# A change to a kernel

A Trainium2 kernel in raw Bass. Each change is traced through the code before it is run; then its result is given, and at the end why.

## The inputs

From the reference program:

~~~python
D_MODEL = 1024
BATCH = 1
SEQ = 2048
DEPTH = 1
DEC_BATCH = 8
DEC_SEQ = 4
PAST_LEN = 16384
PAGE_SIZE = 128
W_A = D_MODEL // 2
HGRN_EXPAND = 128
H_A = W_A // HGRN_EXPAND
DK = HGRN_EXPAND
DV = W_A // H_A
CHUNK = 32
W_B = D_MODEL // 2
POOL_WINDOWS = (2, 4, 8, 16)
N_POOL_GROUPS = len(POOL_WINDOWS)
G_B = W_B // N_POOL_GROUPS
POOL_BUF = max(POOL_WINDOWS) - 1
D_IN = 4 * W_A + 2 * W_B + 2 * D_MODEL
EPS = 1e-6
kernel_name = 'hgrn2_pool_gated_hybrid_step'
_drawn_inputs = setup_inputs
def setup_inputs(seed: int = 0) -> dict:
    key = jax.random.key(seed)
    ks = jax.random.split(key, 14)
    nrm = lambda k, s: jax.random.normal(k, s, jnp.float32)
    return {
        'x_prompt': nrm(ks[0], (BATCH, SEQ, D_MODEL)),
        'x_sample': nrm(ks[1], (DEC_BATCH, DEC_SEQ, D_MODEL)),
        'state_hgrn': 0.5 * nrm(ks[2], (DEPTH, DEC_BATCH, H_A, DK, DV)),
        'state_pool': nrm(ks[3], (DEPTH, DEC_BATCH, POOL_BUF, W_B)),
        'norm_g': 1.0 + 0.02 * nrm(ks[4], (DEPTH, D_MODEL)),
        'w_in': nrm(ks[5], (DEPTH, D_MODEL, D_IN)) * D_MODEL ** -0.5,
        'lb_logits': 0.1 * nrm(ks[6], (DEPTH + 1, W_A)),
        'hgrn_norm_g': 1.0 + 0.02 * nrm(ks[7], (DEPTH, DV)),
        'w_proj_a': nrm(ks[8], (DEPTH, W_A, D_MODEL)) * W_A ** -0.5,
        'w_pool': nrm(ks[9], (DEPTH, N_POOL_GROUPS, G_B, G_B)) * G_B ** -0.5,
        'pool_scale': 1.0 + 0.1 * nrm(ks[10], (DEPTH, W_B)),
        'w_proj_b': nrm(ks[11], (DEPTH, W_B, D_MODEL)) * W_B ** -0.5,
        'w_out': nrm(ks[12], (DEPTH, D_MODEL, D_MODEL)) * D_MODEL ** -0.5,
        'final_norm_g': 1.0 + 0.02 * nrm(ks[13], (D_MODEL,)),
    }
def setup_inputs(seed=0):
    import zlib
    import numpy as np
    out = dict(_drawn_inputs(seed))
    spreads = {}
    factors = {}
    for name, (base, spread) in spreads.items():
        noise = np.random.default_rng([zlib.crc32(name.encode()), seed]).standard_normal(out[name].shape)
        drawn = base * np.exp(spread * noise) if base else spread * noise
        out[name] = __import__('jax').numpy.asarray(drawn.astype(out[name].dtype))
    for name, factor in factors.items():
        out[name] = (out[name] * factor).astype(out[name].dtype)
    return out
~~~

## The kernel

This version passes the check below. Parts that the changes do not touch are left out, as marked.

~~~python
from contextlib import ExitStack
import numpy as np
import concourse.bass as bass
from concourse import mybir
F32 = mybir.dt.float32
F32R = mybir.dt.float32r
U32 = mybir.dt.uint32
ALU = mybir.AluOpType
ACT = mybir.ActivationFunctionType
P = 128
D = 1024
KD = D // P
SEQ = 2048
NB, NT = 8, 4
SAMPLE = NB * NT
T = 416
TILES = (SEQ + SAMPLE) // T
H = 4
G = 4
CHUNK = 32
NG = 3
PT = T - SAMPLE
BUF = 15
WINDOWS = (2, 4, 8, 16)
EPS = 1e-6
QSCALE = float(P) ** -0.5
RAW = 2
RING = 4
AHEAD = RING - 1
UNITS = [(kind, h) for h in range(H) for kind in "fqig"]
# ... lines 31 to 36 left out
NU = len(UNITS)
SLOT = {u: s for s, u in enumerate(UNITS)}
ACCS = []
for _kind, _i in UNITS:
    ACCS += [("ya", _i), ("yb", _i)] if _kind == "y" else [(_kind, _i)]
NA = len(ACCS)
ACC = {a: n for n, a in enumerate(ACCS)}
NZ = 4
LAST_ACC = [ACC[("yb", i)] if kind == "y" else ACC[(kind, i)] for kind, i in UNITS]
MIX_SLOT = {22: 0, 23: 1, 25: 2, 26: 3}
XSQ_SLOT = {28 + 2 * k: k for k in range(KD)}
XNORM = 46
H_SLOT = {47 + k: k for k in range(KD)}
# ... lines 50 to 63 left out
C_NG, C_GN, C_PS, C_FG, C_LB = 0, 8, 9, 13, 21
C_N = 29
Y_ORDER = [k for _, k in sorted([(4 * h + 13, h) for h in range(H)]
                                + [(s + 0.5, 4 + g) for s, g in MIX_SLOT.items()])]
MASKS = 18
ZEROED = 7
LN_EXP = "natural_log_exp_and_others"
LB_STEPS = 8
PE_WARM = (28, 14)
POOL_OUT = 3
RC_FIRST = G + 1
YNORM = 4
def step_kernel(nc, xT, w_all, consts, w_pool, s_in, buf_in, yT, sp_out, pp_out, ss_out, ps_out):
    with ExitStack() as ctx:
        start = (int(nc.sbuf_base) + 63) // 64 * 64
        top = [start]
        def put(name, shape, dt=F32, at=None, parts=P):
            size = 4 * int(np.prod(shape))
            if at is None:
                at = top[0]
                top[0] += (size + 31) // 32 * 32
            return nc.alloc_sbuf_tensor_at(name, [parts, *shape], dt, offset=at)
        def region(size):
            at = top[0]
            top[0] += (size + 31) // 32 * 32
            return at
        B = 4 * T
# ... lines 91 to 103 left out
        hg = [r1 + i * B for i in range(16)] + [r2 + i * B for i in range(8)] + [own, own + B]
# ... lines 105 to 107 left out
        sf = [buf["sf0"], buf["sf1"]]
        qf = [buf["qf0"], buf["qf1"]]
        kin = [buf["kin0"], buf["kin1"]]
# ... lines 111 to 139 left out
                                                               ("y", r3 + 6 * B))}
        xrs = xsq[0]
        xr_at = region(KD * B)
        xres = put("xres", [KD, T], F32, xr_at)
        s0 = [put(f"s0_{i}", [NB, P], F32, at) for i, at in enumerate((r3 + 4 * 4 * P, xr_at))]
        snew = [put(f"snew{i}", [NB, P], F32, at) for i, at in enumerate((r3 + 4 * B, xr_at + 4 * NB * P))]
        ktm = put("ktm", [4, P])
        vtm = put("vtm", [4, P])
        vms = [put(f"vms{i}", [4, P]) for i in range(2)]
        kj2 = put("kj2", [NG, 2, CHUNK])
        kj3 = put("kj3", [NG, 3, CHUNK])
        kj4 = put("kj4", [NG, 4, CHUNK])
        q4 = [put(f"q4_{i}", [NG, 4, CHUNK]) for i in range(2)]
        dprev = put("dprev", [NG, 4])
        dfirst = put("dfirst", [NG, 4])
        dq = put("dq", [NG, 4])
        dg = put("dg", [NG])
        at_sb = put("at_sb", [T])
        ats = put("ats", [SAMPLE])
        carry = put("carry", [H, P])
        EXT = BUF + T
        ext = put("ext", [G, EXT])
        exts = put("exts", [G, NB, BUF + NT])
        pas = put("pas", [NB, BUF + NT])
        pbs = put("pbs", [NB, BUF + NT])
# ... lines 165 to 172 left out
        ones_r = put("ones_r", [P], F32R)
# ... lines 174 to 180 left out
        Z = [ctx.enter_context(nc.psum_tensor(f"Z{i}", [P, 512], F32)) for i in range(NZ)]
        B4, B5, B6, B7 = [ctx.enter_context(nc.psum_tensor(f"B{i}", [P, 512], F32)) for i in range(4, 8)]
        def sem(name):
            return ctx.enter_context(nc.semaphore(name))
# ... lines 185 to 190 left out
        acc_done, tv_done, tk_done, sc_done = sem("acc_done"), sem("tv_done"), sem("tk_done"), sem("sc_done")
        p_done, o_done, ssq_done, mix_done = sem("p_done"), sem("o_done"), sem("ssq_done"), sem("mix_done")
        xssq_done, yssq_done = sem("xssq_done"), sem("yssq_done")
        whi_made, sq_made, sg_made, sb_made = sem("whi_made"), sem("sq_made"), sem("sg_made"), sem("sb_made")
        logf_made, exp_made, osq_made, rst_made = sem("logf_made"), sem("exp_made"), sem("osq_made"), sem("rst_made")
        xsq_made, xrs_made, hhi_made = sem("xsq_made"), sem("xrs_made"), sem("hhi_made")
        yhi_made, mhi_made, ysq_made, yrs_made = sem("yhi_made"), sem("mhi_made"), sem("ysq_made"), sem("yrs_made")
        yln_made, lbe_made = sem("yln_made"), sem("lbe_made")
        wlo_made, kin_made, b_made, d_made = sem("wlo_made"), sem("kin_made"), sem("b_made"), sem("d_made")
        q_made, s_made, s0_copied, og_made = sem("q_made"), sem("s_made"), sem("s0_copied"), sem("og_made")
        t1_made, ylo_made, rc_used, pooled_made = sem("t1_made"), sem("ylo_made"), sem("rc_used"), sem("pooled_made")
        hist_kept, ybm_made, mul_made, mlo_made = sem("hist_kept"), sem("ybm_made"), sem("mul_made"), sem("mlo_made")
        h32_made, hlo_made, y_made, vms_made = sem("h32_made"), sem("hlo_made"), sem("y_made"), sem("vms_made")
        lb_made, zeroed, ptmp_made = sem("lb_made"), sem("zeroed"), sem("ptmp_made")
        x0_summed, gained = sem("x0_summed"), sem("gained")
        kj_made, dq_made, ktm_made = sem("kj_made"), sem("dq_made"), sem("ktm_made")
        ssplit, xsplit, ysplit = sem("ssplit"), sem("xsplit"), sem("ysplit")
        ssplit_hi, xsplit_hi, ysplit_hi = sem("ssplit_hi"), sem("xsplit_hi"), sem("ysplit_hi")
        k_made, win_made, merged = sem("k_made"), sem("win_made"), sem("merged")
        xacc_made, yacc_made, masks = sem("xacc_made"), sem("yacc_made"), sem("masks")
        y_made_pool = sem("y_made_pool")
        z_read = [sem(f"z_read{i}") for i in range(NZ)]
        b4_read, b5_read = sem("b4_read"), sem("b5_read")
        def first(t):
            return isinstance(t, int) and t == 0
        def nth(t, per, i):
            return t * per + (i + 1)
        def acc_ready(t, kind, i):
            return nth(t, NA, ACC[(kind, i)])
        def z_bank(kind, i):
            return Z[ACC[(kind, i)] % NZ]
        def z_sem(kind, i):
            return z_read[ACC[(kind, i)] % NZ]
        def z_done(t, kind, i):
            return nth(t, NA // NZ, ACC[(kind, i)] // NZ)
        def b4_done(t, use, h):
            return nth(t, len(B4_USES), B4_USES.index((use, h))) + 1
        def b5_done(t, use, h):
            return nth(t, len(B5_USES), B5_USES.index((use, h)))
        def landed(t, n):
            return 16 * (t * (NU // RAW) + n // RAW + 1)
        def s_value(t, last, h, i):
            return t * 4 * H + h * (NG + NB if last else 4) + i + 1
        def p_value(t, last, h, i):
            return t * H + h * (3 if last else 1) + i + 1
        def win_value(t, last, g, level, sample=False):
            before = sum(range(1, g + 1)) * (2 if last else 1)
            return t * 10 + before + (2 * level + sample if last else level) + 1
        def pooled_value(t, last, g):
            return t * G + g + 1
        block = ctx.enter_context(nc.Block())
        @block.sync
        def _(sp):
# ... lines 244 to 251 left out
            def tile(t, last):
                for s in range(NU):
                    n = s + RAW
                    if n < NU or not last:
                        sp.wait_ge(wlo_made, nth(t, NU, s))
                        sp.dma_start(wraw[n % RAW][:], w_all[n % NU]).then_inc(w_landed[n % RAW], 16)
                    if s == 29 and not last:
                        sp.wait_ge(ylo_made, nth(t, 8, 7))
                        sp.dma_start(xin[:], xT[t + 1]).then_inc(xin_landed, 16)
                    if s == 11 and not first(t):
                        y_store(t - 1)
                    if s == 6 and last:
                        sp.wait_ge(ysplit, t)
                        sp.dma_start(s0[0][:], s_in[0]).then_inc(s0_landed[0], 16)
                    if s == 14 and last:
                        sp.wait_ge(y_stored, 16 * (TILES - 1))
                        sp.dma_start(s0[1][:], s_in[1]).then_inc(s0_landed[1], 16)
                    if last and s in (15, 19, 23, 27):
                        h = (s - 15) // 4
                        sp.wait_ge(s_made, s_value(t, last, h, NG + NB - 1))
                        sp.dma_start(ss_out[h], snew[min(h, 1)][:]).then_inc(snew_stored, 16)
                        if h < 2:
                            sp.wait_ge(o_done, nth(t, H, h))
                            sp.dma_start(s0[h][:], s_in[h + 2]).then_inc(s0_landed[h], 16)
                    if s == 32:
                        if last:
                            sp.wait_ge(snew_stored, 16 * H)
                        else:
                            sp.wait_ge(y_stored, t * 16)
                        sp.dma_start(xres[:], xT[t]).then_inc(xres_landed, 16)
                if last:
                    sp.dma_start(sp_out, carry[:]).then_inc(ends_stored, 16)
                    sp.wait_ge(ybm_made, nth(t, G, G - 1))
                    sp.dma_start(pp_out, ext[:, :, PT:PT + BUF]).then_inc(ends_stored, 16)
                    sp.dma_start(ps_out, exts[:, :, :, NT:NT + BUF]).then_inc(ends_stored, 16)
                    parts = [(POOL_OUT, POOL_OUT + 2), (0, 2), (POOL_OUT + 2, KD - 1), (KD - 1, KD), (2, POOL_OUT)]
                    for lo, hi in parts:
                        if hi <= POOL_OUT:
                            sp.wait_ge(y_made_pool, hi)
                        else:
                            sp.wait_ge(y_made, t * KD + hi - POOL_OUT)
                        sp.dma_start(yT[t, :, lo:hi, :], xres[:, lo:hi, :]).then_inc(y_stored, 16)
                    sp.wait_ge(ends_stored, 48)
                    sp.wait_ge(snew_stored, 16 * H)
                    sp.wait_ge(y_stored, 16 * (TILES - 1 + len(parts)))
            def y_store(t):
                sp.wait_ge(y_made, nth(t, KD, KD - 1))
                sp.dma_start(yT[t], xres[:]).then_inc(y_stored, 16)
            tile(0, False)
            with sp.Fori(1, TILES - 1) as t:
                tile(t, False)
            tile(TILES - 1, True)
        @block.tensor
        def _(pe):
            def three(out, parts, k_rhs, first, final):
                (wh, wl), (xh, xl) = parts, k_rhs
                pe.matmul(out, wh, xh, start=first, stop=False)
                pe.matmul(out, wh, xl, start=False, stop=False)
                return pe.matmul(out, wl, xh, start=False, stop=final)
            def small(t, last, s):
                for h in range(H):
                    base = 4 * h
                    if s == base + 12:
                        pe.wait_ge(ssplit, nth(t, H, h))
                        pe.wait_ge(b4_read, b4_done(t, "ssq", h) - 1)
                        sum_squares(B4, "head").then_inc(ssq_done, 1)
                    if s == base + 6:
                        pe.wait_ge(z_sem("i", h), z_done(t, "i", h))
                        pe.wait_ge(b5_read, b5_done(t, "tv", h) - 1)
                        transposes(B5, vt, tv_done, vt)
                    if s == base + 7:
                        pe.wait_ge(kj_made, nth(t, 6 * H, 6 * h + 5))
                        if not h:
                            pe.wait_ge(ybm_made, t * G)
                        elif last:
                            pe.wait_ge(s_made, s_value(t, last, h - 1, NG + 3))
                        else:
                            pe.wait_ge(ktm_made, nth(t, H, h - 1))
                        transposes(B7, kj4[:].rearrange("p g j n -> p (g j n)"), tk_done, e4)
                        pe.wait_ge(q_made, nth(t, 3 * H, 3 * h + 1))
                        pe.wait_ge(k_made, nth(t, 2 * H, 2 * h + 1))
                        pe.wait_ge(b4_read, b4_done(t, "scores", h) - 1)
                        for g in range(NG):
                            c = slice(g * P, (g + 1) * P)
# ... lines 336 to 338 left out
                                     kj3[:, g].rearrange("p j n -> p (j n)"))[j]
                                c = slice(g * P + j * CHUNK, g * P + (j + 1) * CHUNK)
                                pe.matmul(B4[0:j * CHUNK, c], k, q2[h % 2][:, c], start=True, stop=True)
                        pe.matmul(B4[0:SAMPLE, PT:T], e2[:, PT:T], e1[:, PT:T], start=True,
                                  stop=True).then_inc(sc_done, 1)
                    if s == base + 8:
                        pe.wait_ge(ktm_made, nth(t, H, h))
                        pe.wait_ge(b5_read, b5_done(t, "tv", h))
                        if h:
                            pe.wait_ge(s_made, s_value(t, last, h - 1, NG + NB - 1 if last else 3))
                        else:
                            pe.wait_ge(ybm_made, t * G)
                        for g in range(NG):
                            mm = pe.matmul(B6[:, g * P:(g + 1) * P], ktm[:, g, :], vtm[:, g, :], start=True, stop=True)
                        if not last:
                            mm = pe.matmul(B6[:, 3 * P:4 * P], ktm[0:CHUNK, 3, :], vtm[0:CHUNK, 3, :], start=True,
                                           stop=True)
                        mm.then_inc(p_done, 1)
                        if last:
                            pe.wait_ge(vms_made, 2 * h + 1)
# ... lines 359 to 361 left out
                    if s == base + 9 and last:
                        pe.wait_ge(s_made, s_value(t, last, h, NG - 1))
                        pe.wait_ge(vms_made, 2 * h + 2)
                        sample_products(B6, vms[1])
                if s in MIX_SLOT:
                    g = MIX_SLOT[s]
                    pe.wait_ge(pooled_made, pooled_value(t, last, g))
                    if g == 1:
                        pe.wait_ge(ktm_made, nth(t, H, H - 1))
                    if g < 2:
                        pe.wait_ge(s_made, s_value(t, last, H - 1, NG + NB - 1 if last else 3))
                    else:
                        pe.wait_ge(ybm_made, nth(t, G, g - 2))
                    pe.matmul((B6, B7)[g % 2][:, 0:T], wpl[:, g, :], pooled[g % 2][:], start=True,
                              stop=True).then_inc(mix_done, 1)
                if s == XNORM and not last:
                    pe.wait_ge(b4_read, b4_done(t, "xssq", 0) - 1)
                    pe.wait_ge(xsplit, t + 1)
                    sum_squares(B4, "x").then_inc(xssq_done, 1)
                if s == YNORM and not first(t):
                    y_squares(t - 1, False)
            def transposes(bank, src, done, rest):
                for g in range(NG):
                    pe.transpose(bank[:, g * P:(g + 1) * P], src[:, g * P:(g + 1) * P], ident[:])
                pe.transpose(bank[0:SAMPLE, 3 * P:4 * P], rest[:, PT:T], ident[:]).then_inc(done, 1)
            def sample_products(bank, v):
                pe.matmul(bank[:], ktm[0:SAMPLE, 3, :], v[0:SAMPLE], start=True, stop=True).then_inc(p_done, 1)
            def y_squares(t, last):
                pe.wait_ge(ysplit, t + 1)
                pe.wait_ge(b5_read, b5_done(t, "yssq", 0) - 1)
                mm = sum_squares(B5, "y", not last)
                if last:
                    pe.wait_ge(ysq_made, nth(t, KD, KD - 1))
                    mm = pe.matmul(B5[:, 0:T], ones_r[:].bitcast(F32), ysq[(KD - 1) % 2][:], start=False, stop=True)
                mm.then_inc(yssq_done, 1)
            def sum_squares(bank, what, final=True):
                pe.matmul(bank[:, 0:T], ones_r[:], sqh[:], start=True, stop=False)
                return pe.matmul(bank[:, 0:T], ones_r[:], sql[what][:], start=False, stop=final)
            def outputs(t, last, h):
                pe.wait_ge(b4_read, b4_done(t, "scores", h))
                pe.wait_ge(b5_read, b5_done(t, "o", h) - 1)
                for g in range(3):
                    c = slice(g * P, (g + 1) * P)
                    pe.matmul(B5[:, c], vtm[:, g, :], at_sb[:, c], start=(g == 0), stop=False,
                              skip_group_check=True)
                a3 = ats[0:SAMPLE, :] if last else at_sb[0:SAMPLE, PT:T]
                pe.matmul(B5[:, PT:T], vtm[0:SAMPLE, 3, :], a3, start=False, stop=False,
                          skip_group_check=True)
                pe.wait_ge(s_made, s_value(t, last, h, NG - 1))
                pe.wait_ge(s0_copied, nth(t, H, h))
                pe.wait_ge(q_made, nth(t, 3 * H, 3 * h + 2))
                for g in range(NG):
                    pe.matmul(B5[:, g * P:(g + 1) * P], s_all[:, g, :],
                              q4[h % 2][:, g].rearrange("p j n -> p (j n)"), start=False, stop=False,
                              skip_group_check=True)
                if not last:
                    mm = pe.matmul(B5[:, PT:T], s_all[:, 3, :], q2[h % 2][:, PT:T], start=False, stop=True,
                                   skip_group_check=True)
                if last:
                    pe.wait_ge(s0_landed[h % 2], 16 * (h // 2 + 1))
                    for b in range(NB):
                        c = PT + b * NT
                        mm = pe.matmul(B5[:, c:c + NT], s0[h % 2][:, b, :], q2[h % 2][:, c:c + NT],
                                       start=False, stop=(b == NB - 1), skip_group_check=True)
                mm.then_inc(o_done, 1)
            def product(t, s, acc, blocks):
                opened(t, acc)
                out = Z[ACC[acc] % NZ][:, 0:T]
                for i, (k, hi, lo, ready, value) in enumerate(blocks):
                    if ready is not None:
                        pe.wait_ge(ready, value)
                    mm = part(s, out, k, hi, lo, i == 0, i == len(blocks) - 1)
                mm.then_inc(acc_done, 1)
            def opened(t, acc):
                n = ACC[acc]
                pe.wait_ge(z_read[n % NZ], t * (NA // NZ) + n // NZ)
            def part(s, out, k, hi, lo, first, final):
                c = slice(k * P, (k + 1) * P)
                return three(out, (whi[s % RING][:, c], wlo[s % RING][:, c]), (hi[:], lo[:]), first, final)
            def tile(t, last):
                for s, (kind, i) in enumerate(UNITS):
                    small(t, last, s)
                    if first(t) and s < 2:
                        if s == 0:
                            first_units()
                        continue
                    pe.wait_ge(wlo_made, nth(t, NU, s))
                    if kind == "y":
                        def ready(k):
                            return (ylo_made, nth(t, 8, Y_ORDER.index(k))) if i == 0 else (None, None)
                        product(t, s, ("ya", i), [(k, yhi[k], ylo[k], *ready(k)) for k in range(4)])
                        product(t, s, ("yb", i), [(k, yhi[k], ylo[k], *ready(k)) for k in range(4, 8)])
                    elif kind == "out" and i < 2:
                        if i == 0:
                            pe.wait_ge(wlo_made, nth(t, NU, s + 1))
                            for u in range(2):
                                opened(t, ("out", u))
                                for k in range(KD - 1):
                                    if u == 0:
                                        pe.wait_ge(mlo_made, nth(t, KD, k))
                                    part(s + u, Z[ACC[("out", u)] % NZ][:, 0:T], k, mhi[k], mlo[k], k == 0, False)
                            pe.wait_ge(mlo_made, nth(t, KD, KD - 1))
                            for u in range(2):
                                part(s + u, Z[ACC[("out", u)] % NZ][:, 0:T], KD - 1, mhi[KD - 1], mlo[KD - 1], False,
                                     True).then_inc(acc_done, 1)
                    elif kind == "out":
                        product(t, s, (kind, i), [(k, mhi[k], mlo[k], None, None) for k in range(KD)])
                    else:
                        product(t, s, (kind, i), [
                            (k, hhi[k], hlo[k], *((hlo_made, nth(t, KD, k)) if s == 0 else (None, None)))
                            for k in range(KD)])
                if last:
                    y_squares(t, True)
            def warm(n):
                for _ in range(n):
                    pe.matmul(B7[:, 0:3 * P], ones_r[:], ones_r[:].unsqueeze(1).broadcast_to([P, 3, P]), start=True,
                              stop=True)
            def first_units():
                for u in range(2):
                    pe.wait_ge(wlo_made, u + 1)
                    for k in range(KD):
                        if u == 0:
                            pe.wait_ge(hhi_made, k + 1)
                        c = slice(k * P, (k + 1) * P)
                        pe.matmul(Z[u][:, 0:T], whi[u][:, c], hhi[k][:], start=(k == 0), stop=False)
                        pe.matmul(Z[u][:, 0:T], wlo[u][:, c], hhi[k][:], start=False, stop=False)
                for k in range(KD):
                    pe.wait_ge(hlo_made, k + 1)
                    for u in range(2):
                        mm = pe.matmul(Z[u][:, 0:T], whi[u][:, k * P:(k + 1) * P], hlo[k][:], start=False,
                                       stop=(k == KD - 1))
                        if k == KD - 1:
                            mm.then_inc(acc_done, 1)
            pe.wait_ge(zeroed, ZEROED)
            warm(PE_WARM[0])
            for i in range(2):
                pe.wait_ge(x0_summed, KD - 3 + i)
                mm = pe.matmul(B4[:, 0:T], ones_r[:].bitcast(F32), h0[i][:], start=(i == 0), stop=(i == 1))
            mm.then_inc(xssq_done, 1)
            warm(PE_WARM[1])
            pe.wait_ge(masks, MASKS)
            pe.wait_ge(wpl_landed, 16)
            tile(0, False)
            with pe.Fori(1, TILES - 1) as t:
                tile(t, False)
            tile(TILES - 1, True)
        @block.scalar
        def _(act):
            def split(t, s_or_n):
                n = s_or_n
                act.wait_ge(w_landed[n % RAW], landed(t, n))
                act.activation(whi[n % RING][:], wraw[n % RAW][:], ACT.Copy).then_inc(whi_made, 1)
            def x_square(t, k):
                if k == 0:
                    act.wait_ge(xin_landed, 16 * t + 16)
                if k >= 3:
                    act.wait_ge(xacc_made, nth(t, KD - 1, k - 3))
                act.activation(xacc[:] if k == 0 else xsq[k % 2][:], xin[:, k, :],
                               ACT.Square).then_inc(xsq_made, 1)
            def x_norm(value):
                act.wait_ge(xssq_done, value)
                act.activation(xrs[:], B4[:, 0:T], ACT.Ln, bias=eps_t[:], scale=1.0 / D).then_inc(b4_read, 1)
            def x_norm_exp(value, b4_value):
                act.wait_ge(b4_read, b4_value)
                act.activation(xrs[:], xrs[:], ACT.Exp, scale=-0.5).then_inc(xrs_made, 1)
            def h_hi(value, k, src=None):
                act.wait_ge(h32_made, (value - 1) * KD + k + 1)
                act.activation(hhi[k][:], (src or h32[k % 2])[:], ACT.Copy).then_inc(hhi_made, 1)
            def sigmoid(t, kind, i, out, done):
                act.wait_ge(acc_done, acc_ready(t, kind, i))
                act.activation(out[:], z_bank(kind, i)[:, 0:T], ACT.Sigmoid).then_inc(done, 1)
# ... lines 533 to 543 left out
            def head_norm(t, h):
                act.wait_ge(ssq_done, nth(t, H, h))
                act.activation(rst[:], B4[:, 0:T], ACT.Ln, bias=eps_t[:], scale=1.0 / P).then_inc(b4_read, 1)
                act.wait_ge(b4_read, b4_done(t, "ssq", h))
                act.activation(rst[:], rst[:], ACT.Exp, scale=-0.5).then_inc(rst_made, 1)
            def tile(t, last):
                for s in range(NU):
# ... lines 551 to 555 left out
                    for h in range(H):
# ... lines 557 to 560 left out
                        if s == 4 * h + 3:
                            act.wait_ge(acc_done, acc_ready(t, "i", h))
                            act.activation(vt[:], z_bank("i", h)[:, 0:T], ACT.Copy).then_inc(z_sem("i", h), 1)
                        if s == 4 * h + 4:
                            sigmoid(t, "g", h, ga[h % 3], sg_made)
                        if s == 4 * h + 6:
                            act.wait_ge(tv_done, nth(t, H, h))
                            act.activation(vtm[:, 0:3, :], B5[:, 0:3 * P].rearrange("p (g v) -> p g v", v=P), ACT.Copy)
                            act.activation(vtm[0:SAMPLE, 3, :], B5[0:SAMPLE, 3 * P:4 * P],
                                           ACT.Copy).then_inc(b5_read, 1)
                        if s == 4 * h + 9:
                            act.wait_ge(o_done, nth(t, H, h))
                            act.activation(osq[:], B5[:, 0:T], ACT.Square).then_inc(osq_made, 1)
                            act.activation(o_sb[:], B5[:, 0:T], ACT.Copy).then_inc(b5_read, 1)
                        if s == 4 * h + 13:
                            act.wait_ge(og_made, nth(t, H, h))
                            act.activation(yhi[h][:], og[h % 2][:], ACT.Copy).then_inc(yhi_made, 1)
                    if s % 4 == 0 and 4 <= s <= 24:
                        act.preload_act_table_set(LN_EXP)
# ... lines 580 to 585 left out
                    for g in range(G):
                        if s == 17 + 2 * g:
# ... lines 588 to 590 left out
                            if last:
                                act.activation(ext[:, g, BUF:BUF + PT], z[:, 0:PT], ACT.Copy)
                                act.activation(exts[:, g, :, BUF:BUF + NT],
                                               z[:, PT:T].rearrange("p (b n) -> p b n", n=NT),
                                               ACT.Copy).then_inc(z_sem("u", g), 1)
                            else:
                                act.activation(ext[:, g, BUF:EXT], z[:, 0:T], ACT.Copy).then_inc(z_sem("u", g), 1)
                        if s == 18 + 2 * g:
                            if g == 3:
                                act.wait_ge(ylo_made, nth(t, 8, Y_ORDER.index(4)))
                            sigmoid(t, "b", g, bg[g % 3], sb_made)
                    if s in MIX_SLOT:
# ... lines 603 to 627 left out
            def y_norm(t):
                act.wait_ge(yssq_done, t + 1)
                act.activation(yrs[:], B5[:, 0:T], ACT.Ln, bias=eps_t[:], scale=1.0 / D).then_inc(b5_read, 1)
                act.wait_ge(b5_read, b5_done(t, "yssq", 0))
                act.activation(yrs[:], yrs[:], ACT.Exp, scale=-0.5).then_inc(yrs_made, 1)
            def y_square(t, j):
                act.wait_ge(z_sem("out", j), z_done(t, "out", j))
                if j >= 3:
                    act.wait_ge(yacc_made, nth(t, KD - 1, j - 3))
                act.activation(yacc[:] if j == 0 else ysq[j % 2][:], xres[:, j, :], ACT.Square).then_inc(ysq_made, 1)
# ... lines 638 to 660 left out
        def _(dve):
            def split(t, n):
                dve.wait_ge(whi_made, nth(t, NU, n))
                dve.tensor_tensor(wlo[n % RING][:], wraw[n % RAW][:], whi[n % RING][:].bitcast(F32),
                                  ALU.subtract).then_inc(wlo_made, 1)
# ... lines 666 to 678 left out
            def gated(t, kind, i, out, made, scalar):
                dve.wait_ge(made, nth(t, 4, i))
                dve.scalar_tensor_tensor(out=out[:], in0=z_bank(kind, i)[:, 0:T], scalar=scalar, in1=out[:],
                                         op0=ALU.mult, op1=ALU.mult).then_inc(z_sem(kind, i), 1)
            def sums(t, last, h):
                dve.wait_ge(logf_made, nth(t, H, h))
                parts = [(0, PT, CHUNK, smask[:, 0:PT]), (PT, T, NT, smask_s[:])] if last else [(0, T, CHUNK, smask[:])]
                for lo, hi, n, mask in parts:
                    ins = dve.tensor_tensor_scan(bc[:, lo:hi], mask, logf[:, lo:hi], 0.0, ALU.mult, ALU.add)
                ins.then_inc(b_made, 1)
                dve.wait_ge(b_made, nth(t, H, h))
                for out, at, sign in ((dd, 0, 1), (dl, 1, -1)):
                    for lo, hi, n, _ in parts:
                        v = bc[:, lo:hi].rearrange("p (c n) -> p c n", n=n)
                        m = n // 2 if at == 0 else n - 1
                        r = v[:, :, m:m + 1].broadcast_to([P, (hi - lo) // n, n])
                        o = out[:, lo:hi].rearrange("p (c n) -> p c n", n=n)
                        a, b = (v, r) if sign == 1 else (r, v)
                        ins = dve.tensor_tensor(o, a, b, ALU.subtract)
                    ins.then_inc(d_made, 1)
# ... lines 699 to 716 left out
            def chunk_decay(h):
                return e3[h % 2][:, 0:PT].rearrange("p (g j n) -> p g j n", g=NG, n=CHUNK)[:, :, :, CHUNK - 1]
            def scores(t, last, h):
                dve.wait_ge(sc_done, nth(t, H, h))
                dve.wait_ge(o_done, t * H + h)
                if h == 0:
                    dve.wait_ge(s_made, t * H * 4)
                dve.tensor_copy(s_all[:, 0, :], carry[:, h, :]).then_inc(s0_copied, 1)
                dve.copy_predicated(at_sb[:, 0:PT], cmask[:].bitcast(U32).rearrange("p a b -> p (a b)"),
                                    B4[:, 0:PT])
                out3, mask3 = (ats[0:SAMPLE, :], cmask_s[0:SAMPLE]) if last else (
                    at_sb[0:SAMPLE, PT:T], cmask[0:SAMPLE, 0:1, 0:SAMPLE])
                dve.copy_predicated(out3, mask3.bitcast(U32).rearrange("p a b -> p (a b)"),
                                    B4[0:SAMPLE, PT:T]).then_inc(b4_read, 1)
            def decayed_keys(t, h):
                dve.wait_ge(k_made, nth(t, 2 * H, 2 * h + 1))
                k2 = e4[:, 0:PT].rearrange("p (g j n) -> p g j n", g=NG, n=CHUNK)
                src = k2[:, :, 0:1, :]
                for j, out in ((1, kj2), (2, kj3), (3, kj4)):
                    d = chunk_decay(h)[:, :, j:j + 1]
                    if j > 1:
                        dve.wait_ge(kj_made, nth(t, 6 * H, 6 * h + 2 * j - 3))
                    dve.tensor_tensor(out[:, :, 0:j, :].rearrange("p g j n -> p g (j n)"),
                                      src.rearrange("p g j n -> p g (j n)"),
                                      d.broadcast_to([P, NG, j * CHUNK]), ALU.mult).then_inc(kj_made, 1)
                    dve.tensor_copy(out[:, :, j, :], k2[:, :, j, :]).then_inc(kj_made, 1)
                    src = out[:]
# ... lines 744 to 753 left out
            def updates(t, last, h):
                for g in range(NG if last else NG + 1):
                    update(t, last, h, g)
                if last:
                    for b in range(4):
                        sample_update(t, h, b)
# ... lines 760 to 792 left out
            def merge(t, j):
                for acc, gate, out, n in (("ya", gA, mA, 0), ("yb", gB, mB, 1)):
                    dve.wait_ge(acc_done, acc_ready(t, acc, j))
                    dve.wait_ge(z_sem("m" + acc[1], j), z_done(t, "m" + acc[1], j))
                    dve.tensor_tensor(out[j % 2][:], z_bank(acc, j)[:, 0:T], gate[j % 3][:],
                                      ALU.mult).then_inc(z_sem(acc, j), 1)
            def merged_rest(t, j):
                dve.wait_ge(mhi_made, nth(t, KD, j))
                dve.tensor_tensor(mlo[j][:], mA[j % 2][:], mhi[j][:].bitcast(F32), ALU.subtract).then_inc(mlo_made, 1)
            def residual(t, j):
                if j == 0:
                    dve.wait_ge(xres_landed, 16 * t + 16)
                dve.wait_ge(acc_done, acc_ready(t, "out", j))
                dve.tensor_tensor(xres[:, j, :], z_bank("out", j)[:, 0:T], xres[:, j, :],
                                  ALU.add).then_inc(z_sem("out", j), 1)
            def tile(t, last):
                for s in range(NU):
# ... lines 810 to 832 left out
                    for h in range(H):
# ... lines 834 to 837 left out
                        if s == 4 * h + 2:
                            gated(t, "q", h, qf[h % 2], sq_made, QSCALE)
                        if s == 4 * h + 4:
                            gated(t, "g", h, ga[h % 3], sg_made, cst[:, C_GN:C_GN + 1])
                            if h and not last:
                                updates(t, last, h - 1)
                            sums(t, last, h)
                            if h and last:
                                updates(t, last, h - 1)
                            queries(t, h)
                        if s == 4 * h + 5:
                            decayed_keys(t, h)
                        if s == 4 * h + 7:
                            scores(t, last, h)
                            dve.wait_ge(tk_done, nth(t, H, h))
                            dve.tensor_copy(ktm[:, 0:3, :], B7[:, 0:3 * P].rearrange("p (g v) -> p g v", v=P))
                            dve.tensor_copy(ktm[0:SAMPLE, 3, :], B7[0:SAMPLE, 3 * P:4 * P]).then_inc(ktm_made, 1)
                        if s == 4 * h + 6:
                            if last:
                                dve.wait_ge(b5_read, b5_done(t, "tv", h))
                                for half in range(2):
                                    dve.tensor_tensor(
                                        vms[half][0:SAMPLE], vtm[0:SAMPLE, 3:4, :].broadcast_to([SAMPLE, 4, P]),
# ... lines 861 to 867 left out
                        if s == 4 * h + 13:
                            dve.wait_ge(yhi_made, nth(t, 8, Y_ORDER.index(h)))
                            dve.tensor_tensor(ylo[h][:], og[h % 2][:], yhi[h][:].bitcast(F32),
                                              ALU.subtract).then_inc(ylo_made, 1)
                    if s % 4 == 0 and 12 <= s <= 24:
                        h = s // 4 - 3
                        dve.wait_ge(b5_read, b5_done(t, "o", h))
                        dve.wait_ge(rst_made, nth(t, H, h))
                        dve.tensor_tensor(og[h % 2][:], o_sb[:], rst[:], ALU.mult).then_inc(t1_made, 1)
# ... lines 877 to 912 left out
            def y_split(t, last):
                dve.wait_ge(yacc_made, nth(t, KD - 1, KD - 3 if last else KD - 2))
                if last:
                    dve.wait_ge(ssq_done, nth(t, H, H - 1))
                else:
                    dve.wait_ge(xssq_done, t + 2)
                split_squares(yacc, "y", (ysplit_hi, ysplit), t + 1)
            def split_squares(src, what, made, value):
                dve.tensor_copy(sqh[:], src[:]).then_inc(made[0], 1)
                dve.wait_ge(made[0], value)
                dve.tensor_tensor(sql[what][:], src[:], sqh[:].bitcast(F32), ALU.subtract).then_inc(made[1], 1)
            def output(t, blocks):
                dve.wait_ge(yrs_made, t + 1)
                for j in blocks:
                    dve.scalar_tensor_tensor(out=xres[:, j, :], in0=xres[:, j, :],
                                             scalar=cst[:, C_FG + j:C_FG + j + 1], in1=yrs[:], op0=ALU.mult,
                                             op1=ALU.mult).then_inc(y_made, 1)
# ... lines 930 to 980 left out
            def step(ins):
                ins.then_inc(masks, 1)
                count[0] += 1
                pool.wait_ge(masks, count[0])
            def x_sum(t, k):
                pool.wait_ge(xsq_made, (t + 1) * KD + k + 1)
                if k > 1:
                    pool.wait_ge(xacc_made, nth(t, KD - 1, k - 2))
                pool.tensor_tensor(xacc[:], xacc[:], xsq[k % 2][:], ALU.add).then_inc(xacc_made, 1)
            def y_sum(t, j):
                pool.wait_ge(ysq_made, nth(t, KD, j))
                if j > 1:
                    pool.wait_ge(yacc_made, nth(t, KD - 1, j - 2))
                pool.tensor_tensor(yacc[:], yacc[:], ysq[j % 2][:], ALU.add).then_inc(yacc_made, 1)
            def wins(level):
                return lambda lo, hi: (pa, pb)[level % 2][:, lo:hi]
# ... lines 997 to 1023 left out
            def tile(t, last):
                for s in range(NU):
                    if s == 0 and not first(t):
                        y_sum(t - 1, KD - 1)
                    for h in range(H):
                        if s == 4 * h + 4:
                            pool.wait_ge(kin_made, nth(t, H, h))
                            pool.wait_ge(exp_made, nth(t, 4 * H, 4 * h + 2))
                            pool.tensor_tensor(e2[:], kin[h % 2][:], e2[:], ALU.mult).then_inc(k_made, 1)
                            pool.wait_ge(exp_made, nth(t, 4 * H, 4 * h + 3))
                            pool.tensor_tensor(e4[:], kin[h % 2][:], e4[:], ALU.mult).then_inc(k_made, 1)
                    for g in range(G):
                        if s == 17 + 2 * g:
                            windows(t, last, g)
                    kind, j = UNITS[s - 1] if s else (None, 0)
                    if kind == "y":
                        pool.wait_ge(z_sem("yb", j), z_done(t, "yb", j))
                        pool.wait_ge(z_sem("ya", j), z_done(t, "ya", j))
                        pool.tensor_tensor(mA[j % 2][:], mA[j % 2][:], mB[j % 2][:], ALU.add).then_inc(merged, 1)
                    if s in XSQ_SLOT and not last and XSQ_SLOT[s]:
                        x_sum(t, XSQ_SLOT[s])
                    if kind == "out" and j:
                        y_sum(t, j)
                if last:
                    pool.wait_ge(gained, POOL_OUT)
                    pool.wait_ge(yrs_made, t + 1)
                    for j in range(POOL_OUT):
                        pool.tensor_tensor(xres[:, j, :], xres[:, j, :], yrs[:], ALU.mult).then_inc(y_made_pool, 1)
# ... lines 1052 to 1077 left out
def column_block(w, c):
    k = w.shape[0] // P
    return w[:, c:c + P].reshape(k, P, P).transpose(1, 0, 2).reshape(P, k * P)
def kernel(x_prompt, x_sample, state_hgrn, state_pool, norm_g, w_in, lb_logits, hgrn_norm_g, w_proj_a, w_pool,
# ... lines 1082 to 1090 left out
    first = {"q": 0, "f": width, "i": 2 * width, "g": 3 * width, "u": 4 * width, "b": 5 * width,
             "ma": 6 * width, "mb": 6 * width + D}
# ... lines 1093 to 1110 left out
    args = [nc.dram_tensor(n, v.shape, mybir.dt.from_np(v.dtype), kind="ExternalInput").ap()
            for n, v in arrays.items()]
    args += [nc.dram_tensor(n, v, F32, kind="ExternalOutput").ap() for n, v in outs.items()]
# ... lines 1114 to 1125 left out
~~~

## The check

Each version is built for the chip and then run in the instruction-level simulator with its race detector on. The run must end, and the outputs must be finite and agree with the reference within bounds. A version can fail by a data race, a semaphore race, a deadlock, NaN or inf, wrong values, a read of memory that it has not written, or a refusal by the build. The simulator fills memory that was never written with NaN and refuses most reads of bytes that still belong to an earlier tile.

## Change 1, to the kernel above

~~~diff
--- before.py
+++ after.py
@@ -69,7 +69,6 @@
 ZEROED = 7
 LN_EXP = "natural_log_exp_and_others"
 LB_STEPS = 8
-PE_WARM = (28, 14)
 POOL_OUT = 3
 RC_FIRST = G + 1
 YNORM = 4
@@ -143,8 +142,11 @@
         xres = put("xres", [KD, T], F32, xr_at)
         s0 = [put(f"s0_{i}", [NB, P], F32, at) for i, at in enumerate((r3 + 4 * 4 * P, xr_at))]
         snew = [put(f"snew{i}", [NB, P], F32, at) for i, at in enumerate((r3 + 4 * B, xr_at + 4 * NB * P))]
-        ktm = put("ktm", [4, P])
-        vtm = put("vtm", [4, P])
+        tm_at = [region(4 * 4 * P) for _ in range(2)]
+        ktm, vtm = put("ktm", [4, P], F32, tm_at[0]), put("vtm", [4, P], F32, tm_at[1])
+        ktm_hi, vtm_hi = put("ktm_hi", [NG, P], F32R, tm_at[0]), put("vtm_hi", [NG, P], F32R, tm_at[1])
+        ktm_lo = put("ktm_lo", [NG, P], F32R, hg[names.index("d")])
+        vtm_lo = [put(f"vtm_lo{i}", [NG, P], F32R, hg[names.index(f"sf{i}")]) for i in range(2)]
         vms = [put(f"vms{i}", [4, P]) for i in range(2)]
         kj2 = put("kj2", [NG, 2, CHUNK])
         kj3 = put("kj3", [NG, 3, CHUNK])
@@ -155,6 +157,8 @@
         dq = put("dq", [NG, 4])
         dg = put("dg", [NG])
         at_sb = put("at_sb", [T])
+        at_lo = [put(f"at_lo{i}", [PT], F32R, hg[names.index(f"qf{i}")]) for i in range(2)]
+        at_hi = [put(f"at_hi{i}", [PT], F32R, hg[names.index(f"kin{i}")]) for i in range(2)]
         ats = put("ats", [SAMPLE])
         carry = put("carry", [H, P])
         EXT = BUF + T
@@ -195,7 +199,7 @@
         logf_made, exp_made, osq_made, rst_made = sem("logf_made"), sem("exp_made"), sem("osq_made"), sem("rst_made")
         xsq_made, xrs_made, hhi_made = sem("xsq_made"), sem("xrs_made"), sem("hhi_made")
         yhi_made, mhi_made, ysq_made, yrs_made = sem("yhi_made"), sem("mhi_made"), sem("ysq_made"), sem("yrs_made")
-        yln_made, lbe_made = sem("yln_made"), sem("lbe_made")
+        ath_made, lbe_made = sem("ath_made"), sem("lbe_made")
         wlo_made, kin_made, b_made, d_made = sem("wlo_made"), sem("kin_made"), sem("b_made"), sem("d_made")
         q_made, s_made, s0_copied, og_made = sem("q_made"), sem("s_made"), sem("s0_copied"), sem("og_made")
         t1_made, ylo_made, rc_used, pooled_made = sem("t1_made"), sem("ylo_made"), sem("rc_used"), sem("pooled_made")
@@ -204,6 +208,7 @@
         lb_made, zeroed, ptmp_made = sem("lb_made"), sem("zeroed"), sem("ptmp_made")
         x0_summed, gained = sem("x0_summed"), sem("gained")
         kj_made, dq_made, ktm_made = sem("kj_made"), sem("dq_made"), sem("ktm_made")
+        ktl_made, vtl_made, atl_made = sem("ktl_made"), sem("vtl_made"), sem("atl_made")
         ssplit, xsplit, ysplit = sem("ssplit"), sem("xsplit"), sem("ysplit")
         ssplit_hi, xsplit_hi, ysplit_hi = sem("ssplit_hi"), sem("xsplit_hi"), sem("ysplit_hi")
         k_made, win_made, merged = sem("k_made"), sem("win_made"), sem("merged")
@@ -303,11 +308,11 @@
             tile(TILES - 1, True)
         @block.tensor
         def _(pe):
-            def three(out, parts, k_rhs, first, final):
+            def three(out, parts, k_rhs, first, final, **check):
                 (wh, wl), (xh, xl) = parts, k_rhs
-                pe.matmul(out, wh, xh, start=first, stop=False)
-                pe.matmul(out, wh, xl, start=False, stop=False)
-                return pe.matmul(out, wl, xh, start=False, stop=final)
+                pe.matmul(out, wh, xh, start=first, stop=False, **check)
+                pe.matmul(out, wh, xl, start=False, stop=False, **check)
+                return pe.matmul(out, wl, xh, start=False, stop=final, **check)
             def small(t, last, s):
                 for h in range(H):
                     base = 4 * h
@@ -326,7 +331,7 @@
                         elif last:
                             pe.wait_ge(s_made, s_value(t, last, h - 1, NG + 3))
                         else:
-                            pe.wait_ge(ktm_made, nth(t, H, h - 1))
+                            pe.wait_ge(ktl_made, nth(t, H, h - 1))
                         transposes(B7, kj4[:].rearrange("p g j n -> p (g j n)"), tk_done, e4)
                         pe.wait_ge(q_made, nth(t, 3 * H, 3 * h + 1))
                         pe.wait_ge(k_made, nth(t, 2 * H, 2 * h + 1))
@@ -342,14 +347,15 @@
                         pe.matmul(B4[0:SAMPLE, PT:T], e2[:, PT:T], e1[:, PT:T], start=True,
                                   stop=True).then_inc(sc_done, 1)
                     if s == base + 8:
-                        pe.wait_ge(ktm_made, nth(t, H, h))
-                        pe.wait_ge(b5_read, b5_done(t, "tv", h))
+                        pe.wait_ge(ktl_made, nth(t, H, h))
+                        pe.wait_ge(vtl_made, nth(t, H, h))
                         if h:
                             pe.wait_ge(s_made, s_value(t, last, h - 1, NG + NB - 1 if last else 3))
                         else:
                             pe.wait_ge(ybm_made, t * G)
                         for g in range(NG):
-                            mm = pe.matmul(B6[:, g * P:(g + 1) * P], ktm[:, g, :], vtm[:, g, :], start=True, stop=True)
+                            mm = three(B6[:, g * P:(g + 1) * P], (ktm_hi[:, g, :], ktm_lo[:, g, :]),
+                                       (vtm_hi[:, g, :], vtm_lo[h % 2][:, g, :]), True, True)
                         if not last:
                             mm = pe.matmul(B6[:, 3 * P:4 * P], ktm[0:CHUNK, 3, :], vtm[0:CHUNK, 3, :], start=True,
                                            stop=True)
@@ -367,7 +373,7 @@
                     g = MIX_SLOT[s]
                     pe.wait_ge(pooled_made, pooled_value(t, last, g))
                     if g == 1:
-                        pe.wait_ge(ktm_made, nth(t, H, H - 1))
+                        pe.wait_ge(ktl_made, nth(t, H, H - 1))
                     if g < 2:
                         pe.wait_ge(s_made, s_value(t, last, H - 1, NG + NB - 1 if last else 3))
                     else:
@@ -398,12 +404,12 @@
                 pe.matmul(bank[:, 0:T], ones_r[:], sqh[:], start=True, stop=False)
                 return pe.matmul(bank[:, 0:T], ones_r[:], sql[what][:], start=False, stop=final)
             def outputs(t, last, h):
-                pe.wait_ge(b4_read, b4_done(t, "scores", h))
+                pe.wait_ge(atl_made, nth(t, H, h))
                 pe.wait_ge(b5_read, b5_done(t, "o", h) - 1)
-                for g in range(3):
+                for g in range(NG):
                     c = slice(g * P, (g + 1) * P)
-                    pe.matmul(B5[:, c], vtm[:, g, :], at_sb[:, c], start=(g == 0), stop=False,
-                              skip_group_check=True)
+                    three(B5[:, c], (vtm_hi[:, g, :], vtm_lo[h % 2][:, g, :]), (at_hi[h % 2][:, c], at_lo[h % 2][:, c]),
+                          g == 0, False, skip_group_check=True)
                 a3 = ats[0:SAMPLE, :] if last else at_sb[0:SAMPLE, PT:T]
                 pe.matmul(B5[:, PT:T], vtm[0:SAMPLE, 3, :], a3, start=False, stop=False,
                           skip_group_check=True)
@@ -472,10 +478,6 @@
                             for k in range(KD)])
                 if last:
                     y_squares(t, True)
-            def warm(n):
-                for _ in range(n):
-                    pe.matmul(B7[:, 0:3 * P], ones_r[:], ones_r[:].unsqueeze(1).broadcast_to([P, 3, P]), start=True,
-                              stop=True)
             def first_units():
                 for u in range(2):
                     pe.wait_ge(wlo_made, u + 1)
@@ -493,12 +495,10 @@
                         if k == KD - 1:
                             mm.then_inc(acc_done, 1)
             pe.wait_ge(zeroed, ZEROED)
-            warm(PE_WARM[0])
             for i in range(2):
                 pe.wait_ge(x0_summed, KD - 3 + i)
                 mm = pe.matmul(B4[:, 0:T], ones_r[:].bitcast(F32), h0[i][:], start=(i == 0), stop=(i == 1))
             mm.then_inc(xssq_done, 1)
-            warm(PE_WARM[1])
             pe.wait_ge(masks, MASKS)
             pe.wait_ge(wpl_landed, 16)
             tile(0, False)
@@ -565,9 +565,12 @@
                             sigmoid(t, "g", h, ga[h % 3], sg_made)
                         if s == 4 * h + 6:
                             act.wait_ge(tv_done, nth(t, H, h))
-                            act.activation(vtm[:, 0:3, :], B5[:, 0:3 * P].rearrange("p (g v) -> p g v", v=P), ACT.Copy)
+                            act.activation(vtm_hi[:], B5[:, 0:3 * P].rearrange("p (g v) -> p g v", v=P), ACT.Copy)
                             act.activation(vtm[0:SAMPLE, 3, :], B5[0:SAMPLE, 3 * P:4 * P],
                                            ACT.Copy).then_inc(b5_read, 1)
+                        if s == 4 * h + 7:
+                            act.wait_ge(b4_read, b4_done(t, "scores", h))
+                            act.activation(at_hi[h % 2][:], at_sb[:, 0:PT], ACT.Copy).then_inc(ath_made, 1)
                         if s == 4 * h + 9:
                             act.wait_ge(o_done, nth(t, H, h))
                             act.activation(osq[:], B5[:, 0:T], ACT.Square).then_inc(osq_made, 1)
@@ -841,6 +844,8 @@
                             gated(t, "g", h, ga[h % 3], sg_made, cst[:, C_GN:C_GN + 1])
                             if h and not last:
                                 updates(t, last, h - 1)
+                            if h and last:
+                                dve.wait_ge(p_done, p_value(t, last, h - 1, 0))
                             sums(t, last, h)
                             if h and last:
                                 updates(t, last, h - 1)
@@ -848,10 +853,20 @@
                         if s == 4 * h + 5:
                             decayed_keys(t, h)
                         if s == 4 * h + 7:
+                            dve.wait_ge(b5_read, b5_done(t, "tv", h))
+                            dve.tensor_tensor(vtm_lo[h % 2][:], B5[:, 0:PT].rearrange("p (g v) -> p g v", v=P),
+                                              vtm_hi[:].bitcast(F32), ALU.subtract).then_inc(vtl_made, 1)
+                            dve.wait_ge(tk_done, nth(t, H, h))
+                            b7 = B7[:, 0:PT].rearrange("p (g v) -> p g v", v=P)
+                            dve.tensor_copy(ktm_hi[:], b7)
+                            dve.tensor_copy(ktm[0:SAMPLE, 3, :], B7[0:SAMPLE, 3 * P:4 * P]).then_inc(ktm_made, 1)
+                            dve.wait_ge(ktm_made, nth(t, H, h))
+                            dve.tensor_tensor(ktm_lo[:], b7, ktm_hi[:].bitcast(F32), ALU.subtract).then_inc(ktl_made, 1)
                             scores(t, last, h)
-                            dve.wait_ge(tk_done, nth(t, H, h))
-                            dve.tensor_copy(ktm[:, 0:3, :], B7[:, 0:3 * P].rearrange("p (g v) -> p g v", v=P))
-                            dve.tensor_copy(ktm[0:SAMPLE, 3, :], B7[0:SAMPLE, 3 * P:4 * P]).then_inc(ktm_made, 1)
+                        if s == 4 * h + 8:
+                            dve.wait_ge(ath_made, nth(t, H, h))
+                            dve.tensor_tensor(at_lo[h % 2][:], at_sb[:, 0:PT], at_hi[h % 2][:].bitcast(F32),
+                                              ALU.subtract).then_inc(atl_made, 1)
                         if s == 4 * h + 6:
                             if last:
                                 dve.wait_ge(b5_read, b5_done(t, "tv", h))
~~~

### Trace

1. Hunks in order.
- `PE_WARM` removed.
- `ktm`, `vtm` placed at `tm_at`; `ktm_hi`, `vtm_hi` (F32R, [NG,P]) alias their first 1536 bytes; `ktm_lo` lies on buffer "d", `vtm_lo[i]` on `sf{i}`.
- `at_lo[i]` on `qf{i}`, `at_hi[i]` on `kin{i}`.
- `yln_made` becomes `ath_made`; `ktl_made`, `vtl_made`, `atl_made` are new.
- `three` forwards `**check`.
- PE slot base+7: the B7 wait moves to `ktl_made`.
- PE slot base+8: waits `ktl_made`, `vtl_made`; three matmuls per 128 columns of B6.
- Mix g=1 waits `ktl_made`.
- `outputs`: waits `atl_made` instead of `b4_read`; three matmuls per block into B5.
- `warm` and its two calls removed (B7).
- ACT: slot 4h+6 writes `vtm_hi`; slot 4h+7 writes `at_hi`.
- DVE: `p_done` wait before `sums` in the last tile; slot 4h+7 makes `vtm_lo`, `ktm_hi`, `ktm_lo`, then `scores`; slot 4h+8 makes `at_lo`.

2. Sizes. B = 4·416 = 1664 bytes. Each aliased tensor is 384·4 = 1536 bytes and fits its host buffer. `tm_at` takes 2·2048 bytes, what the two old `put` calls took. Block 3 of `ktm` starts at byte 1536, outside `ktm_hi`. No growth.

3. Removed blocks. `warm` held no wait and no increment; `zeroed`, `masks`, `wpl_landed` waits stay. No printed line uses `yln_made`; the left-out parts (lines 533 to 543, 603 to 627, 638 to 660) are not visible.

4. Legality. GpSimd gets no new operand. Each new DVE `tensor_tensor` has at most one PSUM input (B5, or `b7`). Hi parts are written as F32R by an ACT Copy or `tensor_copy`, lo parts by subtraction; all dtypes are 4 bytes, and in `three` both operands are F32R.

5. B5 readers. Does the new DVE read of B5 collide or get overwritten? It follows `dve.wait_ge(b5_read, b5_done(t, "tv", h))`, so the ACT reads and the `vtm_hi` write have ended: the increment sits on the second copy, and the Trainium skill, "PSUM — Partial Sum Buffer", gives the ScalarE and VectorE queues as strict FIFO. The next B5 writer is `outputs(h)`, behind `atl_made` ≥ 4t+h+1, which DVE raises at slot 4h+8, after the slot 4h+7 read. Closed by the `atl_made` wait.

6. B7. Transposes for head h wait `ktl_made` ≥ 4t+h, the last B7 read of head h−1. In the last tile they wait `s_value(4, True, h−1, 6)`, raised in `updates` at slot 4h+4, later on DVE than `ktm_lo` of h−1. For h=0 they wait `ybm_made` ≥ 4t. The mix into B7 waits `ktl_made` ≥ 4t+4. `ktm_lo` reads `ktm_hi` after `ktm_made` ≥ 4t+h+1.

7. Accumulation. In B6 each g issues start=True, then two adds, before the next start; the later start clears bits, not the finished data. In B5 only g=0's first matmul starts; g=1 and g=2 find clear bits, overwrite, then add. Columns 384:416 are overwritten by the `a3` matmul. Values equal hi·hi + hi·lo + lo·hi.

8. `ktm_lo` on "d". `sums(h+1)` writes `dd` at slot 4h+8; PE reads `ktm_lo` at its slot 4h+8. In the last tile the new wait `p_value(4, True, h−1, 0)` = 16+3(h−1)+1 names exactly the first `p_done` of head h−1. In other tiles `updates(h−1)` comes before `sums(h)`; `update` is left out, and it consumes B6. For head 3 the next `sums` is in the next tile, after DVE has waited on later PE `acc_done` values. ACT's read of `dd` for head h precedes the `exp_made` count 4h+4 that Pool waits on, `k_made`, and `decayed_keys` at slot 4h+5, so the write at 4h+7 is behind it.

9. `vtm_lo[h%2]` on `sf`. The next writer is the f sigmoid of head h+2, behind `acc_done` for unit 4h+8. PE issues the B6 products in `small` before that unit, and matmuls end in program order. `outputs(h)` also reads `vtm_lo`; its call is left out (lines 359 to 361). ACT waits `o_done` at 4h+9, ahead of the f sigmoid of head h+2. That wait covers the read. An `acc_done` wait covers `at_lo` against the q sigmoid of h+2 (unit 4h+9); the `o_done` wait covers `at_hi` against `kin` of h+2, whose writer is left out.

10. Earlier readers of the host buffers. `kin[h%2]` is read by Pool at 4h+4; PE waits `k_made` ≥ 8t+2h+2 before `sc_done`, DVE `scores` waits `sc_done`, ACT waits `b4_read`. `qf[h%2]` is read in `queries(h)` at slot 4h+4; `at_lo` is written three waits later on DVE, behind `q_made` → PE → `sc_done`.

11. Reorder at DVE slot 4h+7. `dve.wait_ge(o_done, t * H + h)` sits inside `scores`, which now comes after the `ktm_hi` and `vtm_lo` writes. Are readers of head h−1 done? `tk_done` for h is raised at PE base+7, after all PE work of slots 4h+4 and 4h+5 (`outputs(h−1)`, `sample_products`). `vtm_lo` for h follows `tv_done` at PE slot 4h+6 through ACT. Closed by matmul order.

12. `at_sb`. ACT reads it after `b4_read` reaches `b4_done("scores", h)`, raised on the second `copy_predicated`, after the first. `scores(h+1)` rewrites it after `o_done` ≥ 4t+h+1, which follows `atl_made` and `ath_made`. The `a3` read is covered because `atl_made` follows `scores` on DVE.

13. Deadlock, t=0, h=0. PE slot 7 raises `tk_done`=1, `sc_done`=1. DVE slot 7 needs `b5_read` (ACT slot 6, needs PE slot 6), `tk_done`, `sc_done`: all met. ACT slot 7 waits for DVE slot 7; ACT's weight `split` position is left out. With AHEAD=3, the split at slot s serves unit s+3, needing PE's unit s−1 finished. PE slot 9 waits `atl_made`=1, from DVE slot 8.

14. What precedes `at_lo` in DVE slot 4h+8? The h loop handles head h before head h+1, so `at_lo(h)` is issued before `gated(t, "g", h+1)`, which needs unit 4h+7, already issued by PE before slot 4h+8. ACT slot 7 for h=0 also holds the copy of ("i", 1) at 4·1+3, unit 6, after the `at_hi` copy; it frees a Z bank for unit 10 only. DVE's left-out lines 810 to 832 at slot 8 likely need only earlier units. No cycle appears. Last tile: the `p_done` wait at DVE slot 4h+4 comes after `at_lo(h−1)` in the same slot, and PE raises `p_done` after `ktl_made`/`vtl_made` from slot 4h+3. Counts: each new semaphore rises once per head per tile, matching `nth(t, H, h)`, reaching 20 at t=4, h=3.

15. Weighing. No printed line shows an unordered access, a cycle or an illegal operand. The riskiest new access is `ktm_lo` over "d", rewritten by `sums(h+1)`: closed by `dve.wait_ge(p_done, p_value(t, last, h - 1, 0))` in the last tile and by `updates` before `sums` elsewhere. Next are the aliases on `sf`, `qf`, `kin`, whose `hg` regions are shared with later phases in left-out lines. The forecast is a pass, with a data race on an alias the most likely failure otherwise.

Verdict before the run: it passes the check (chance of passing: 66 in 100).

### Result

The version passed the check.

## Why change 1 passed

A near version read memory that it had not written, or went out of bounds:

~~~text
RuntimeError: Attempt to read data for sbuf tensor at_sb_196 (id: 153) accessed memory that's potentially conflicting with
  - at_lo_197 (line 84, 
~~~

From that version to this one:

~~~diff
--- before.py
+++ after.py
@@ -157,7 +157,6 @@
         dq = put("dq", [NG, 4])
         dg = put("dg", [NG])
-        at_at = region(B)
-        at_sb = put("at_sb", [T], F32, at_at)
-        at_lo = put("at_lo", [PT], F32R, at_at)
+        at_sb = put("at_sb", [T])
+        at_lo = [put(f"at_lo{i}", [PT], F32R, hg[names.index(f"qf{i}")]) for i in range(2)]
         at_hi = [put(f"at_hi{i}", [PT], F32R, hg[names.index(f"kin{i}")]) for i in range(2)]
         ats = put("ats", [SAMPLE])
@@ -410,5 +409,5 @@
                 for g in range(NG):
                     c = slice(g * P, (g + 1) * P)
-                    three(B5[:, c], (vtm_hi[:, g, :], vtm_lo[h % 2][:, g, :]), (at_hi[h % 2][:, c], at_lo[:, c]),
+                    three(B5[:, c], (vtm_hi[:, g, :], vtm_lo[h % 2][:, g, :]), (at_hi[h % 2][:, c], at_lo[h % 2][:, c]),
                           g == 0, False, skip_group_check=True)
                 a3 = ats[0:SAMPLE, :] if last else at_sb[0:SAMPLE, PT:T]
@@ -867,5 +866,5 @@
                         if s == 4 * h + 8:
                             dve.wait_ge(ath_made, nth(t, H, h))
-                            dve.tensor_tensor(at_lo[:], at_sb[:, 0:PT], at_hi[h % 2][:].bitcast(F32),
+                            dve.tensor_tensor(at_lo[h % 2][:], at_sb[:, 0:PT], at_hi[h % 2][:].bitcast(F32),
                                               ALU.subtract).then_inc(atl_made, 1)
                         if s == 4 * h + 6:
~~~

The fragile place is `at_sb`. `scores` fills it with `dve.copy_predicated(at_sb[:, 0:PT], cmask...)`, which writes only where the mask is set, while `act.activation(at_hi[h % 2][:], at_sb[:, 0:PT], ACT.Copy)` reads all 384 columns. The skipped elements must keep an earlier write under the name `at_sb` (that fill and `cmask` are left out). The rule is the check's: most reads of bytes still belonging to another tensor are refused.

The near version put `at_lo` at `at_at`, so the subtraction of head 0 handed bytes 0 to 1536 of `at_sb` to `at_lo`. The message names both tensors but no instruction; the refused read is likely head 1's, in the `at_hi` copy. The `a3` read, bytes 1536 to 1664, lies outside `at_lo`.

`at_lo = [put(..., hg[names.index(f"qf{i}")]) ...]` keeps `at_sb` unshared. The subtraction writes all of `at_lo[h % 2]` before `outputs` passes `atl_made`, and it follows `queries(t, h)` on DVE.

If the skipped elements were zero, the in-place subtraction would leave 0 − 0 there, so the near version's refusal is likely the checker's alone (not run). The simulator pass settles nothing about the chip.

The trace in hindsight. Steps 9 and 10 decided it by covering `at_lo` on `qf`. Step 12 ordered the accesses to `at_sb` but never noted that `copy_predicated` writes it only in part, the risk the near version exposes; step 15 ranked `ktm_lo` first instead. Step 10 is false in "three waits later": outside the last tile at least nine printed waits lie between `queries` and the `at_lo` write (three in `decayed_keys`, five at slot 4h+7, `ath_made`). Steps 8, 9, 13 and 14 rested on left-out lines (`update`, ACT's read of `dd`, the `outputs` call, the `split` position). The run settles, for the simulator, those doubts, `yln_made` and the shared `hg` regions.

To carry over. When a change places a new tensor over an existing buffer to save SBUF, check whether all that the old name's next read covers is rewritten before that read; a buffer filled by `copy_predicated` keeps the elements it skips and, unless they are refilled, cannot be shared where a later read covers them and is one of the reads that this check refuses (most reads of bytes still belonging to another tensor).
